# Input projection re-tiled from twelve 448-column blocks to ten 512-column blocks plus a 256-column tail, with K and V columns moved first and attention started one block pair earlier

A Trainium2 kernel in raw Bass, reviewed for correctness before it was run.

## The reference

~~~python
import jax, jax.numpy as jnp
from jax import lax
import numpy as np
D_MODEL = 2048
BATCH = 1
SEQ = 256
DEPTH = 1
CHUNK = 64
WINDOW = 128
WINDOW_CHUNKS = WINDOW // CHUNK
ATTN_WIDTH = D_MODEL // 2
ATTN_HEAD_DIM = 64
ATTN_HEADS = ATTN_WIDTH // ATTN_HEAD_DIM
ATTN_KV_HEADS = max(1, ATTN_HEADS // 8)
ATTN_KV_WIDTH = ATTN_KV_HEADS * ATTN_HEAD_DIM
RET_WIDTH = D_MODEL - ATTN_WIDTH
RET_HEADS = 4
RET_HEAD_DIM = RET_WIDTH // RET_HEADS
D_MIX = ATTN_WIDTH + RET_WIDTH
D_FF = ((8 * D_MODEL // 3 + 255) // 256) * 256
ROPE_BASE = 10000.0
EPS = 1e-6
IN_SPLITS = (ATTN_WIDTH, ATTN_KV_WIDTH, ATTN_KV_WIDTH, RET_WIDTH, RET_WIDTH, RET_WIDTH, RET_WIDTH)
D_IN = sum(IN_SPLITS)
kernel_name = 'hybrid_swa_sink_retention_macaron'
def rms_norm(x, w):
    xf = x.astype(jnp.float32)
    y = xf * lax.rsqrt(jnp.mean(xf * xf, axis=-1, keepdims=True) + EPS)
    return (y * w.astype(jnp.float32)).astype(x.dtype)
def swiglu(h, w_gate, w_up, w_down):
    return (jax.nn.silu(h @ w_gate) * (h @ w_up)) @ w_down
def chunk_shift(t, j):
    if j == 0:
        return t
    return jnp.concatenate([jnp.zeros_like(t[:, :j]), t[:, :-j]], axis=1)
def sliding_window_sink_attention(q, k, v, sinks):
    b, s, hq, dh = q.shape
    hkv = k.shape[2]
    g = hq // hkv
    nc = s // CHUNK
    qc = q.reshape(b, nc, CHUNK, hkv, g, dh)
    kc = k.reshape(b, nc, CHUNK, hkv, dh)
    vc = v.reshape(b, nc, CHUNK, hkv, dh)
    offsets = list(range(WINDOW_CHUNKS - 1, -1, -1))
    kb = jnp.concatenate([chunk_shift(kc, j) for j in offsets], axis=2)
    vb = jnp.concatenate([chunk_shift(vc, j) for j in offsets], axis=2)
    chunk_idx = jnp.arange(nc)
    valid = jnp.concatenate(
        [jnp.broadcast_to((chunk_idx >= j)[:, None], (nc, CHUNK)) for j in offsets], axis=1)
    logits = jnp.einsum('bnqhgd,bnkhd->bnhgqk', qc, kb).astype(jnp.float32) * (dh ** -0.5)
    logits = jnp.where(valid[None, :, None, None, None, :], logits, -jnp.inf)
    sink = jnp.broadcast_to(sinks.astype(jnp.float32).reshape(hkv, g)[None, None, :, :, None, None],
                            logits.shape[:-1] + (1,))
    probs = jax.nn.softmax(jnp.concatenate([logits, sink], axis=-1), axis=-1)[..., :-1]
    out = jnp.einsum('bnhgqk,bnkhd->bnqhgd', probs.astype(v.dtype), vb)
    return out.reshape(b, s, hq * dh)
def rotary(t):
    s, d = t.shape[1], t.shape[-1]
    inv_freq = ROPE_BASE ** (-jnp.arange(0, d, 2, dtype=jnp.float32) / d)
    ang = jnp.arange(s, dtype=jnp.float32)[:, None] * inv_freq[None, :]
    cos, sin = jnp.cos(ang)[None, :, None, :], jnp.sin(ang)[None, :, None, :]
    t1, t2 = t[..., : d // 2], t[..., d // 2:]
    return jnp.concatenate([t1 * cos - t2 * sin, t1 * sin + t2 * cos], axis=-1)
def multiscale_retention(q, k, v):
    b, s, h, dk = q.shape
    dv = v.shape[-1]
    nc = s // CHUNK
    log_gamma = jnp.log(1.0 - 2.0 ** (-5.0 - jnp.arange(h, dtype=jnp.float32)))
    n = jnp.arange(CHUNK, dtype=jnp.float32)
    diff = n[:, None] - n[None, :]
    dmat = jnp.where(diff >= 0, jnp.exp(log_gamma[:, None, None] * jnp.maximum(diff, 0.0)), 0.0)
    xi = jnp.exp(log_gamma[:, None] * (n + 1.0))
    zeta = jnp.exp(log_gamma[:, None] * (CHUNK - 1.0 - n))
    gamma_c = jnp.exp(log_gamma * CHUNK)
    qc = q.reshape(b, nc, CHUNK, h, dk)
    kc = k.reshape(b, nc, CHUNK, h, dk)
    vc = v.reshape(b, nc, CHUNK, h, dv)
    scores = jnp.einsum('bnchd,bnmhd->bnhcm', qc, kc) * dmat[None, None]
    inner = jnp.einsum('bnhcm,bnmhe->bnche', scores, vc)
    qs = qc.transpose(1, 0, 3, 2, 4)
    ks = (kc.transpose(1, 0, 3, 2, 4)) * zeta[None, None, :, :, None]
    vs = vc.transpose(1, 0, 3, 2, 4)
    def step(state, inp):
        qi, ki, vi = inp
        cross = jnp.einsum('bhcd,bhde->bhce', qi, state) * xi[None, :, :, None]
        state = gamma_c[None, :, None, None] * state + jnp.einsum('bhcd,bhce->bhde', ki, vi)
        return state, cross
    state0 = jnp.zeros((b, h, dk, dv), jnp.float32)
    _, cross = lax.scan(step, state0, (qs, ks, vs))
    cross = cross.transpose(1, 0, 3, 2, 4)
    return (inner + cross).reshape(b, s, h, dv)
def head_group_mixer(h, w_in, attn_sinks, ret_gn_w, w_out):
    b, s, _ = h.shape
    p = h @ w_in
    bounds = list(np.cumsum(IN_SPLITS)[:-1])
    a_q, a_k, a_v, r_q, r_k, r_v, r_g = jnp.split(p, bounds, axis=-1)
    attn_out = sliding_window_sink_attention(
        a_q.reshape(b, s, ATTN_HEADS, ATTN_HEAD_DIM),
        a_k.reshape(b, s, ATTN_KV_HEADS, ATTN_HEAD_DIM),
        a_v.reshape(b, s, ATTN_KV_HEADS, ATTN_HEAD_DIM),
        attn_sinks)
    rq = rotary(r_q.astype(jnp.float32).reshape(b, s, RET_HEADS, RET_HEAD_DIM))
    rk = rotary(r_k.astype(jnp.float32).reshape(b, s, RET_HEADS, RET_HEAD_DIM)) * (RET_HEAD_DIM ** -0.5)
    rv = r_v.astype(jnp.float32).reshape(b, s, RET_HEADS, RET_HEAD_DIM)
    ro = multiscale_retention(rq, rk, rv)
    mu = jnp.mean(ro, axis=-1, keepdims=True)
    var = jnp.mean(jnp.square(ro - mu), axis=-1, keepdims=True)
    ro = ((ro - mu) * lax.rsqrt(var + EPS)).reshape(b, s, RET_WIDTH) * ret_gn_w.astype(jnp.float32)
    ret_out = (jax.nn.silu(r_g.astype(jnp.float32)) * ro).astype(h.dtype)
    return jnp.concatenate([attn_out, ret_out], axis=-1) @ w_out
def setup_inputs(seed: int = 0) -> dict:
    key = jax.random.key(seed)
    ks = jax.random.split(key, 16)
    def normal(k, shape, scale):
        return jax.random.normal(k, shape, jnp.float32) * scale
    return {
        'x': normal(ks[0], (BATCH, SEQ, D_MODEL), 1.0),
        'norm_ffn1_w': 1.0 + normal(ks[1], (DEPTH, D_MODEL), 0.02),
        'ffn1_w_gate': normal(ks[2], (DEPTH, D_MODEL, D_FF), D_MODEL ** -0.5),
        'ffn1_w_up': normal(ks[3], (DEPTH, D_MODEL, D_FF), D_MODEL ** -0.5),
        'ffn1_w_down': normal(ks[4], (DEPTH, D_FF, D_MODEL), D_FF ** -0.5),
        'norm_mix_w': 1.0 + normal(ks[5], (DEPTH, D_MODEL), 0.02),
        'w_in': normal(ks[6], (DEPTH, D_MODEL, D_IN), D_MODEL ** -0.5),
        'attn_sinks': normal(ks[7], (DEPTH, ATTN_HEADS), 1.0),
        'ret_gn_w': 1.0 + normal(ks[8], (DEPTH, RET_WIDTH), 0.02),
        'w_out': normal(ks[9], (DEPTH, D_MIX, D_MODEL), D_MIX ** -0.5),
        'norm_ffn2_w': 1.0 + normal(ks[10], (DEPTH, D_MODEL), 0.02),
        'ffn2_w_gate': normal(ks[11], (DEPTH, D_MODEL, D_FF), D_MODEL ** -0.5),
        'ffn2_w_up': normal(ks[12], (DEPTH, D_MODEL, D_FF), D_MODEL ** -0.5),
        'ffn2_w_down': normal(ks[13], (DEPTH, D_FF, D_MODEL), D_FF ** -0.5),
        'norm_final_w': 1.0 + normal(ks[14], (D_MODEL,), 0.02),
    }
def reference(x, norm_ffn1_w, ffn1_w_gate, ffn1_w_up, ffn1_w_down, norm_mix_w, w_in, attn_sinks,
              ret_gn_w, w_out, norm_ffn2_w, ffn2_w_gate, ffn2_w_up, ffn2_w_down, norm_final_w):
    for l in range(DEPTH):
        x = x + 0.5 * swiglu(rms_norm(x, norm_ffn1_w[l]), ffn1_w_gate[l], ffn1_w_up[l], ffn1_w_down[l])
        x = x + head_group_mixer(rms_norm(x, norm_mix_w[l]), w_in[l], attn_sinks[l], ret_gn_w[l], w_out[l])
        x = x + 0.5 * swiglu(rms_norm(x, norm_ffn2_w[l]), ffn2_w_gate[l], ffn2_w_up[l], ffn2_w_down[l])
    return rms_norm(x, norm_final_w)
_drawn_inputs = setup_inputs
def setup_inputs(seed=0):
    import zlib
    import numpy as np
    out = dict(_drawn_inputs(seed))
    spreads = {}
    factors = {'norm_ffn1_w': 5.322,
     'norm_mix_w': 3.399,
     'attn_sinks': 171.817,
     'ret_gn_w': 64.432,
     'norm_ffn2_w': 32.869,
     'norm_final_w': 21.64}
    for name, (base, spread) in spreads.items():
        noise = np.random.default_rng([zlib.crc32(name.encode()), seed]).standard_normal(out[name].shape)
        drawn = base * np.exp(spread * noise) if base else spread * noise
        out[name] = __import__('jax').numpy.asarray(drawn.astype(out[name].dtype))
    for name, factor in factors.items():
        out[name] = (out[name] * factor).astype(out[name].dtype)
    return out
~~~

## The kernel before

This version passed the check below.

Parts that the change does not touch are left out, as marked.

~~~python
from contextlib import ExitStack
import numpy as np
import concourse.bass as bass
from concourse import mybir
P = 128
D = 2048
SEQ = 256
T = SEQ // P
KT = D // P
F = 5632
W = 512
NF = F // W
ND = D // W
D_IN = 5376
WI = 448
NI = D_IN // WI
CH = 64
HD = 64
KV = 2
QUAD = 4
NQ = 16 // QUAD
RH = 4
RD = 256
A_K, A_V, R_Q, R_V, R_G = 1024, 1152, 1280, 3328, 4352
EPS = 1e-6
RAW = 4
LEAD = 4
HALF = 2 * W
G_FFN = [0, 3 * NF + NI + 4]
G_IN = 3 * NF
G_OUT = G_IN + NI
HALVES = 8 * (G_FFN[1] + 3 * NF)
X_FFN = [2, 2 + 4 * NF + 8]
X_OUT = 2 + 4 * NF
FFN1, MIX, FFN2, FINAL = range(4)
PAIRS = KT // 2
LATE = 2
SQ = 32
TURNED = 8
XT_PIECES = [(0, 2), (2, 4), (4, 8), (8, 12), (12, 16)]
XT_PIECE_OF_PAIR = [next(i for i, (a, b) in enumerate(XT_PIECES) if a <= 2 * p < b) for p in range(PAIRS)]
EARLY = 2
ALU = mybir.AluOpType
ACT = mybir.ActivationFunctionType
AX = mybir.AxisListType
# ... lines 46 to 48 left out
def build(nc, x_d, xT_d, norms_d, g1, u1, d1, w_in, sinks_d, gn_d, w_out, g2, u2, d2, fw_d, ident_d, cos_d, sin_d,
          decay_d, out_d):
    ffn_w = [(g1, u1, d1), (g2, u2, d2)]
    with ExitStack() as ctx:
        def sb(name, shape, dt=F32, stack=ctx):
            return stack.enter_context(nc.sbuf_tensor(name, shape, dt))
        def sem(name):
            return ctx.enter_context(nc.semaphore(name))
# ... lines 57 to 90 left out
        with ExitStack() as ffn:
            hT_hi = sb("hT_hi", [P, 4, SEQ], F32R, ffn)
            hT_lo = sb("hT_lo", [P, 4, SEQ], F32R, ffn)
            sg = sb("sg", [P, T, W], F32, ffn)
            h = sb("h", [P, T, W], F32, ffn)
        q_in = sb("q_in", [P, T, QUAD * HD])
        qT_full = sb("qT", [P, T, QUAD * P])
        qT = qT_full[0:HD, :, :]
        kT_all = sb("kT_all", [HD, KV, T, 2, P])
        v_all = sb("v_all", [P, KV, T, 2, HD])
        kT = sb("kT", [HD, T, 2, P])
        v = sb("v", [P, T, 2, HD])
        probs = sb("probs", [P, T, QUAD, P])
        probsT = sb("probsT", [P, T, QUAD * P])
        att = sb("att", [P, T, QUAD * HD])
        sb("off_line", [P, 32])
        attT_hi = sb("attT_hi", [P, KT // 2, SEQ], F32R)
        attT_lo = sb("attT_lo", [P, KT // 2, SEQ], F32R)
        last_hT_hi, last_hT_lo = attT_hi[:, 0:4, :], attT_lo[:, 0:4, :]
        rot_a = q_in[:].rearrange("p t (q c) -> p t q c", q=2)
        rot_b = qT_full[:, 0, :].rearrange("p (t q c) -> p t q c", t=T, q=2)
        rqT = probs[:].rearrange("p t h c -> p (t h c)")[:, 0:2 * SEQ].rearrange("p (k s) -> p k s", k=2)
        rkT = probs[:].rearrange("p t h c -> p (t h c)")[:, 2 * SEQ:4 * SEQ].rearrange("p (k s) -> p k s", k=2)
        scores = probsT[:, 0, 0:3 * P]
        y_raw = probsT[:, 1, :].rearrange("p (t c) -> p t c", t=T)
        y = att
        xT_raw = proj[:].rearrange("p t c -> p (t c)")[:, 0:KT * SEQ].rearrange("p (k s) -> p k s", k=KT)
        final_w = proj[:, 0, 0:D]
        normed = proj[:, :, D:2 * D]
        ps = ctx.enter_context(nc.psum_tensor("ps", [P, 8, W], F32))
        B_GATE, B_UP, B_DOWN = 0, 2, 4
# ... lines 122 to 197 left out
        def f32(ap):
            return ap.bitcast(F32)
        def rot_view(half, head):
            qk = proj[:, :, R_Q:R_V].rearrange("p t (q h d) -> p t q h d", q=2, h=RH)
            return qk[:, :, :, head, half * (RD // 2):(half + 1) * (RD // 2)]
        @block.sync
        def _(sp):
            def load(g, s, src, width=W):
                if not (isinstance(g, int) and g == 0):
                    sp.wait_ge(lo_ready, 8 * g + 2 * s - 6)
                dst = raw[:, s, :].rearrange("p (k c) -> p k c", k=4)[:, :, 0:width]
                sp.dma_start(dst, src).then_inc(raw_loaded[s], 16)
            def rows(w, r0, c0, width=W):
                return w[bass.ds(r0, 4 * P), bass.ds(c0, width)].rearrange("(k p) c -> p k c", p=P)
            def load_ffn_in(f, g, i, loaded=0):
# ... lines 213 to 219 left out
            def load_ffn(f):
                load_ffn_in(f, G_FFN[f], 0, RAW * (f == 0))
                if f == 0:
                    for t, t_d in ((sinks, sinks_d), (gn_w, gn_d), (cos, cos_d), (sin, sin_d), (decay, decay_d)):
                        sp.dma_start(t[:], t_d).then_inc(mix_consts, 16)
                else:
                    sp.wait_ge(retT_lo_ready, RH)
                    sp.dma_start(final_w, fw_d.partition_broadcast(P)).then_inc(fw_loaded, 16)
                with sp.Fori(1, NF) as i:
                    g = 3 * i + (G_FFN[f] - 1)
# ... lines 230 to 233 left out
            for i in range(2):
                sp.dma_start(raw[:, 0, i * HALF:(i + 1) * HALF].rearrange("p (k c) -> p k c", k=2),
                             g1[2 * P * i:2 * P * (i + 1), 0:W].rearrange("(k p) c -> p k c", p=P)
                             ).then_inc((first_half_loaded, raw_loaded[0])[i], 16)
            for s in range(1, RAW):
                kt0, kt1 = XT_PIECES[s + 1]
                sp.dma_start(xT_raw[:, kt0:kt1, :], xT_d[:, kt0:kt1, :]).then_inc(xT_loaded[s + 1], 16)
                load(0, s, rows(g1, 4 * P * s, 0))
            for n in range(ND):
                cols = slice(n * W, (n + 1) * W)
                sp.dma_start(x[:, :, cols], xv[:, :, cols]).then_inc(x_loaded[n], 16)
            sp.dma_start(ident[:], ident_d).then_inc(ident_loaded, 16)
            load_ffn(0)
            with sp.Fori(0, NI) as b:
                for s in range(4):
                    load(b + G_IN, s, rows(w_in, 4 * P * s, b * WI, WI), WI)
            for part in range(2):
                for n in range(ND):
                    for u in range(2):
                        s = 2 * (n % 2) + u
                        load(G_OUT + 2 * part + n // 2, s, rows(w_out, D // 2 * part + 4 * P * u, n * W))
            load_ffn(1)
            ov = out_d.rearrange("(t p) c -> p t c", p=P)
            for t in range(T):
                for n in range(ND):
                    sp.wait_ge(out_ready[t], n + 1)
                    sp.dma_start(ov[:, t, n * W:(n + 1) * W], normed[:, t, n * W:(n + 1) * W]).then_inc(stored, 16)
            sp.wait_ge(stored, 16 * T * ND)
        @block.tensor
        def _(pe):
            def half(g, k, a_hi, a_lo, kt, bank, first, last, width=W):
                pe.wait_ge(lo_ready, 8 * g + (k + 1))
                for j in range(2):
                    for t in range(T):
# ... lines 268 to 272 left out
                        mm = pe.matmul(out, xl, wh, start=False, stop=last and j == 1)
                mm.then_inc(half_used, 1)
            def early_half(k):
                pe.wait_ge(hi_ready, k + 1)
# ... lines 277 to 288 left out
                for j in range(2):
                    for t in range(T):
                        mm = pe.matmul(outs[t], xT_lo[:, 2 * k + j, t * P:(t + 1) * P], w_hi[:, k % LEAD, j, :],
                                       start=False, stop=False)
                mm.then_inc(half_used, 1)
            def turn(bank, col, src):
                return pe.transpose(ps[0:src.shape[1], bank, col:col + P], src, ident[:])
            def turn_x(norm, p):
# ... lines 297 to 312 left out
                for j in range(2):
                    for t in range(T):
                        kt = 2 * p + j
                        mm = turn(bank, j * SEQ + t * P, x[:, t, kt * P:(kt + 1) * P])
                mm.then_inc(xT_turned, 1)
            def wide(norm, g, bank):
                for k in range(8):
                    if norm == FFN1 and bank == B_GATE and k < EARLY:
# ... lines 321 to 327 left out
            def turn_last_h(f):
                pe.wait_ge(h_ready, 2 * (NF * f + NF - 1) + 2)
                for b in range(2):
                    for j in range(2):
                        for t in range(T):
                            mm = turn(B_GATE + b, j * SEQ + t * P, h[:, t, (2 * b + j) * P:(2 * b + j + 1) * P])
                    mm.then_inc(hT_turned, 1)
            def down(f, g, i, last=False):
                pe.wait_ge(hT_lo_ready, 2 * (NF * f + i) + 2)
# ... lines 337 to 343 left out
            def last_down(f, g):
# ... lines 345 to 358 left out
                for t in range(T):
                    for n in range(ND - LATE, ND):
                        if t == 0:
                            pe.wait_ge(x_added, 4 * i + (X_FFN[f] + n - 1))
                        for kt in range(4):
# ... lines 364 to 370 left out
                            mm = pe.matmul(out, xl, wh, start=False, stop=kt == 3)
                        mm.then_inc(last_done, 1)
            def ffn(f):
                norm = (FFN1, FFN2)[f]
# ... lines 375 to 388 left out
                last_down(f, G_FFN[f] + 3 * NF - 1)
            def logits(quad):
                pe.wait_ge(kT_ready, 3)
                pe.wait_ge(qT_ready, quad)
                pe.wait_ge(kT_in_ready, quad)
                for t in range(T):
                    for hh in range(QUAD):
                        for c in range(2):
                            n = CH if t == 0 and c == 0 else 2 * CH
                            mm = pe.matmul(ps[c * CH:(c + 1) * CH, B_DOWN + 2 + t, hh * P:hh * P + n],
                                           qT[:, t, hh * P + c * CH:hh * P + (c + 1) * CH],
                                           kT[:, t, c, 0:n], start=True, stop=True)
                mm.then_inc(logits_ready, 1)
            def weigh(quad):
                pe.wait_ge(probsT_a, quad)
                pe.wait_ge(probsT_b, quad)
                pe.wait_ge(v_in_ready, quad)
                for t in range(T):
                    for hh in range(QUAD):
                        for c in range(2):
                            col = (t * QUAD + hh) * HD
                            mm = pe.matmul(ps[c * CH:(c + 1) * CH, B_DOWN + 2, col:col + HD],
                                           probsT[:, t, hh * P + c * CH:hh * P + (c + 1) * CH],
                                           v[:, t, c, :], start=True, stop=True)
                mm.then_inc(pv_done, 1)
            def in_projection():
                def pair(i, quad=None):
                    for e in range(2):
                        pe.wait_ge(proj_ready, 2 * i + (e + 1))
                        for k in range(8):
                            if quad is None and e == 0:
                                pe.wait_ge(xT_lo_ready, PAIRS * MIX + k + 1)
                            if quad is not None and (e, k) == (0, 3):
                                pe.wait_ge(attT_lo_ready, quad)
                            half(2 * i + (G_IN + e), k, xT_hi, xT_lo, 2 * k, B_GATE + 2 * e, k == 0, k == 7, WI)
                            if quad is not None and (e, k) == (0, 1):
                                pe.wait_ge(kT_ready, 3)
                                pe.wait_ge(q_in_ready, quad)
                                for t in range(T):
                                    for hh in range(QUAD):
                                        mm = turn(B_DOWN + t, hh * P, q_in[:, t, hh * HD:(hh + 1) * HD])
                                mm.then_inc(q_turned, 1)
                            if quad is not None and (e, k) == (0, 3):
                                logits(quad)
                            if quad is not None and (e, k) == (1, 0):
                                pe.wait_ge(probs_ready, quad)
                                for t in range(T):
                                    for hh in range(QUAD):
                                        mm = turn(B_DOWN + t, hh * P, probs[:, t, hh, :])
                                mm.then_inc(probs_turned, 1)
                            if quad is not None and (e, k) == (1, 2):
                                weigh(quad)
                            if quad is not None and (e, k) == (1, 5):
                                pe.wait_ge(att_ready, quad)
                                for k2 in range(2):
                                    for t in range(T):
                                        mm = turn(B_DOWN + 3, k2 * SEQ + t * P, att[:, t, k2 * P:(k2 + 1) * P])
                                mm.then_inc(att_turned, 1)
                with pe.Fori(0, 2) as i:
                    pair(i)
                pe.wait_ge(proj_ready, 2 + 3)
                for g in range(KV):
                    for t in range(T):
                        mm = turn(B_DOWN, (g * T + t) * P, proj[:, t, A_K + g * HD:A_K + (g + 1) * HD])
                mm.then_inc(k_turned, 1)
                with pe.Fori(1, NQ + 1) as quad:
                    pair(quad + 1, quad)
            def retention_start(hd):
                pe.wait_ge(rot, 6 * (hd + 1))
                pe.wait_ge(proj_ready, 2 + NI)
                if hd:
                    pe.wait_ge(rqT_ready, hd)
                    pe.wait_ge(rkT_ready, hd)
                for qk in range(2):
                    for dt in range(2):
                        for t in range(T):
                            c0 = R_Q + qk * RH * RD + hd * RD + dt * P
                            mm = turn(B_GATE + qk, dt * SEQ + t * P, proj[:, t, c0:c0 + P])
                mm.then_inc(rqk_turned, 1)
            def retention_scores(hd):
                pe.wait_ge(rqT_ready, hd + 1)
# ... lines 470 to 472 left out
                for m in range(T):
                    for dt in range(2):
                        mm = pe.matmul(ps[:, B_UP, 2 * P * m:2 * P * m + SEQ - m * P], rkT[:, dt, m * P:(m + 1) * P],
                                       rqT[:, dt, m * P:SEQ], start=dt == 0, stop=dt == 1)
                mm.then_inc(scores_done, 1)
            def retention_out(hd):
                pe.wait_ge(scores_ready, hd + 1)
                if hd:
                    pe.wait_ge(y_raw_ready, T * hd)
                for t in range(T):
                    for m in range(t + 1):
                        c0 = 2 * P * m + (t - m) * P
                        mm = pe.matmul(ps[:, B_UP + 1, t * RD:(t + 1) * RD], scores[:, c0:c0 + P],
                                       proj[:, m, R_V + hd * RD:R_V + (hd + 1) * RD], start=m == 0, stop=m == t)
                mm.then_inc(ret_done, 1)
            def retention_turn(hd):
                pe.wait_ge(y_ready, hd + 1)
                for k2 in range(2):
                    for t in range(T):
                        mm = turn(B_UP, k2 * SEQ + t * P, y[:, t, k2 * P:(k2 + 1) * P])
                mm.then_inc(y_turned, 1)
            def warm_up(products):
                for _ in range(products):
# ... lines 496 to 528 left out
        def _(act):
            def split(g, k, first=False):
# ... lines 531 to 538 left out
                dst = w_hi[:, k % LEAD, :, :].rearrange("p k c -> p (k c)")
                act.activation(dst, raw[:, s, (k % 2) * HALF:(k % 2 + 1) * HALF], ACT.Copy).then_inc(hi_ready, 1)
            def position(g, k):
                if not (isinstance(g, int) and 8 * g + k + LEAD >= HALVES):
                    split(g, k + LEAD)
# ... lines 544 to 566 left out
            def silu(f, g, i):
                act.wait_ge(half_used, 8 * g + 8)
                for t in range(T):
                    if not (isinstance(i, int) and f == 0):
                        act.wait_ge(h_ready, 2 * i + (T * NF * f + t - 1))
                    act.activation(sg[:, t, :], ps[:, B_GATE + t, :], ACT.Silu,
                                   scale=rstd[:, (FFN1, FFN2)[f], t:t + 1]).then_inc(silu_done, 1)
            def hT(f, i, dst=hT_hi, bank=B_DOWN):
                for b in range(2):
                    act.wait_ge(hT_turned, 2 * i + (T * NF * f + b + 1))
                    act.activation(dst[:, 2 * b:2 * b + 2, :].rearrange("p k s -> p (k s)"), ps[:, bank + b, :],
                                   ACT.Copy).then_inc(hT_hi_ready, 1)
            def ffn(f):
                g0 = G_FFN[f]
# ... lines 581 to 606 left out
                for k in range(8):
                    position(g, k)
                    if f == 0:
                        if k in (3, 5):
                            xT(MIX, k - 3)
                            xT(MIX, k - 2)
                            squares(MIX, (k - 3) // 2)
                        if k == 7:
                            for p in range(4, PAIRS):
                                xT(MIX, p)
                            for n in (2, 3):
                                squares(MIX, n)
                    elif k in (2, 3):
                        squares(FINAL, k - 2)
            def proj_out(b, bank):
                act.wait_ge(half_used, 8 * b + (8 * G_IN + 8))
                for t in range(T):
                    a = act.activation(proj[:, t, bass.ds(b * WI, WI)], ps[:, bank + t, 0:WI], ACT.Copy,
                                       scale=rstd[:, MIX, t:t + 1])
                a.then_inc(proj_ready, 1)
            def in_pair(i, j=None):
                for k in range(16):
                    position(2 * i + G_IN, k)
                    if k == 7:
                        proj_out(2 * i, B_GATE)
                    if k == 15:
                        proj_out(2 * i + 1, B_UP)
                    if j is None:
                        continue
                    if k == 1:
                        act.wait_ge(q_turned, j + 1)
                        act.activation(qT.rearrange("p t c -> p (t c)"),
                                       ps[0:HD, B_DOWN:B_DOWN + 2, :].rearrange("p t c -> p (t c)"),
                                       ACT.Copy).then_inc(qT_ready, 1)
                    if k == 4:
                        act.wait_ge(neg_m_ready, j + 1)
# ... lines 643 to 651 left out
                    if k == 8:
                        act.wait_ge(probs_turned, j + 1)
                        act.activation(probsT[:, 0, :], ps[:, B_DOWN, :], ACT.Copy).then_inc(probsT_a, 1)
                    if k == 13:
                        act.wait_ge(att_turned, j + 1)
                        act.activation(attT_hi[:, bass.ds(2 * j, 2), :], ps[:, B_DOWN + 3, :].rearrange(
                            "p (k s) -> p k s", k=2), ACT.Copy).then_inc(attT_hi_ready, 1)
            act.dma_start(norms[:], norms_d).then_inc(norms_loaded, 16)
            for i in range(2):
                kt0, kt1 = XT_PIECES[i]
                act.dma_start(xT_raw[:, kt0:kt1, :], xT_d[:, kt0:kt1, :]).then_inc(xT_loaded[i], 16)
            act.sem_inc(proj_ready, 2)
            act.wait_ge(zeros_ready, 1)
            act.activation(warm[:], junk[:, 0, 0:2], ACT.Copy)
            for k in range(LEAD):
                split(0, k, first=True)
                if k == 0:
                    act.wait_ge(norms_loaded, 16)
                xT(FFN1, k)
            ffn(0)
            act.wait_ge(rstd_ready, MIX + 1)
            with act.Fori(0, 2) as i:
                in_pair(i)
            with act.Fori(0, NQ) as j:
                in_pair(j + 2, j)
            for q in range(32):
                if q % 4 == 1 and 5 <= q <= 17:
                    hd = q // 4 - 1
                    act.wait_ge(y_turned, hd + 1)
                    for k2 in range(2):
                        a = act.activation(xT_hi[:, 8 + 2 * hd + k2, :], ps[:, B_UP, k2 * SEQ:(k2 + 1) * SEQ],
                                           ACT.Copy, scale=gn_w[:, 2 * hd + k2:2 * hd + k2 + 1])
                    a.then_inc(retT_hi_ready, 1)
                position(G_OUT, q)
                if q % 4 == 0 and q < 16:
                    hd = q // 4
                    act.wait_ge(rqk_turned, hd + 1)
                    act.activation(rqT.rearrange("p k s -> p (k s)"), ps[:, B_GATE, :],
                                   ACT.Copy).then_inc(rqT_ready, 1)
                    gate = proj[:, :, R_G + hd * RD:R_G + (hd + 1) * RD]
                    if hd == 0:
                        act.wait_ge(proj_ready, 2 + NI)
                    act.activation(gate, gate, ACT.Silu).then_inc(gate_ready, 1)
                if q % 4 == 0 and 4 <= q <= 16:
# ... lines 696 to 708 left out
            def scale_first(n):
                yb = normed[:, 0, n * W:(n + 1) * W]
                act.activation(yb, yb, ACT.Copy, scale=rstd[:, FINAL, 0:1]).then_inc(out_ready[0], 1)
            def late_square(t, i):
                act.wait_ge(x_final, LATE * t + i + 1)
# ... lines 714 to 723 left out
        def _(dve):
            def split(g, k):
# ... lines 726 to 728 left out
                dve.tensor_tensor(w_lo[:, k % LEAD, :, :].rearrange(flat),
                                  raw[:, k // 2, (k % 2) * HALF:(k % 2 + 1) * HALF],
                                  f32(w_hi[:, k % LEAD, :, :].rearrange(flat)), ALU.subtract).then_inc(lo_ready, 1)
            def position(g, k):
                if not (isinstance(g, int) and 8 * g + k + LEAD >= HALVES):
                    split(g, k + LEAD)
# ... lines 735 to 759 left out
            def turn_h(f, i, part):
# ... lines 761 to 770 left out
                if part == TURNED - 1:
                    m.then_inc(hT_turned, 2)
            def hT(f, i, hi=hT_hi, lo=hT_lo, bank=B_DOWN):
                for b in range(2):
                    dve.wait_ge(hT_hi_ready, 2 * i + (T * NF * f + b + 1))
# ... lines 776 to 785 left out
            def ffn(f):
# ... lines 787 to 816 left out
                for k in range(8 if f == 0 else 2 * (ND - LATE)):
# ... lines 818 to 830 left out
                    if f == 0 and k == 7:
                        xT(MIX, 4)
                        xT(MIX, 5)
                        position(g, k)
                        xT(MIX, 6)
                        xT(MIX, 7)
                        mean_square(MIX)
            def weigh_final(t, n):
                cols = slice(n * W, (n + 1) * W)
                if t == 0 and n < ND - LATE:
                    dve.wait_ge(x_added, X_FFN[1] + 4 * (NF - 1) + n + 1)
                dve.tensor_tensor(normed[:, t, cols], x[:, t, cols], final_w[:, cols],
                                  ALU.mult).then_inc(x_weighted, 1)
            def in_pair(i, j=None):
                for k in range(16):
                    position(2 * i + G_IN, k)
                    if j is None:
                        continue
                    if k == 3:
                        dve.wait_ge(logits_ready, j + 1)
                        first = ps[0:CH, B_DOWN + 2, :].rearrange("p (h c) -> p h c", h=QUAD)
                        dve.memset(first[:, :, CH:2 * CH], -3.0e38).then_inc(soft, 1)
                        dve.wait_ge(soft, 4 * j + 1)
                        dve.tensor_reduce(lmax[:], ps[:, B_DOWN + 2:B_DOWN + 4, :].rearrange(
                            "p t (h c) -> p (t h) c", h=QUAD), AX.X, ALU.max).then_inc(soft, 1)
                        dve.wait_ge(soft, 4 * j + 2)
                        dve.scalar_tensor_tensor(out=neg_m[:], in0=lmax[:], scalar=-HD ** -0.5,
                                                 in1=neg_sinks[:, bass.ds(8 * j, 8)], op0=ALU.mult,
                                                 op1=ALU.min).then_inc(neg_m_ready, 1)
                        dve.wait_ge(neg_m_ready, j + 1)
                        dve.tensor_tensor(sink_m[:], sinks[:, bass.ds(8 * j, 8)], neg_m[:],
                                          ALU.add).then_inc(sink_m_ready, 1)
                    if k == 8:
# ... lines 864 to 867 left out
                        dve.wait_ge(probs_turned, j + 1)
                        dve.tensor_copy(probsT[:, 1, :], ps[:, B_DOWN + 1, :]).then_inc(probsT_b, 1)
                    if k == 10:
                        dve.wait_ge(pv_done, j + 1)
# ... lines 872 to 876 left out
                    if k == 13:
                        dve.wait_ge(attT_hi_ready, j + 1)
                        dve.tensor_tensor(attT_lo[:, bass.ds(2 * j, 2), :],
                                          ps[:, B_DOWN + 3, :].rearrange("p (k s) -> p k s", k=2),
                                          f32(attT_hi[:, bass.ds(2 * j, 2), :]),
                                          ALU.subtract).then_inc(attT_lo_ready, 1)
            dve.memset(junk[:], 0.0).then_inc(zeros_ready, 1)
            dve.sem_inc(x_added, X_FFN[0])
            dve.sem_inc(attT_lo_ready, 1)
            for k in range(LEAD):
                split(0, k)
                if k == 0:
                    dve.wait_ge(norms_loaded, 16)
                xT(FFN1, k)
            ffn(0)
            dve.wait_ge(mix_consts, 16 * 5)
            dve.tensor_scalar(neg_sinks[:], sinks[:], -1.0, None, ALU.mult).then_inc(neg_sinks_ready, 1)
            with dve.Fori(0, 2) as i:
                in_pair(i)
            dve.wait_ge(k_turned, 1)
            dve.wait_ge(kT_zeroed, 1)
            turned = ps[0:HD, B_DOWN, :].rearrange("p (g t c) -> p g t c", g=KV, t=T)
            dve.tensor_copy(kT_all[:, :, :, 1, :], turned).then_inc(kT_ready, 1)
            dve.tensor_copy(kT_all[:, :, :, 0, 0:CH], turned[:, :, :, 0:CH]).then_inc(kT_ready, 1)
            dve.tensor_copy(kT_all[:, :, 1, 0, CH:2 * CH], turned[:, :, 0, CH:2 * CH]).then_inc(kT_ready, 1)
            dve.wait_ge(neg_sinks_ready, 1)
            with dve.Fori(0, NQ) as j:
                in_pair(j + 2, j)
            for q in range(32):
                if q % 4 == 1 and 5 <= q <= 17:
                    hd = q // 4 - 1
                    dve.wait_ge(retT_hi_ready, hd + 1)
                    for k2 in range(2):
                        a = dve.scalar_tensor_tensor(
                            out=xT_lo[:, 8 + 2 * hd + k2, :], in0=ps[:, B_UP, k2 * SEQ:(k2 + 1) * SEQ],
                            scalar=gn_w[:, 2 * hd + k2:2 * hd + k2 + 1], in1=f32(xT_hi[:, 8 + 2 * hd + k2, :]),
                            op0=ALU.mult, op1=ALU.subtract)
                    a.then_inc(retT_lo_ready, 1)
                position(G_OUT, q)
                if q % 4 == 3:
                    add(G_OUT, q, q // 4 % ND, 1.0)
                if q % 4 == 0 and q < 16:
                    hd = q // 4
                    dve.wait_ge(rqk_turned, hd + 1)
                    dve.tensor_copy(rkT.rearrange("p k s -> p (k s)"), ps[:, B_GATE + 1, :]).then_inc(rkT_ready, 1)
                if q % 4 == 2 and q < 16:
                    hd = q // 4
# ... lines 924 to 958 left out
            for n in range(ND):
                yb = normed[:, 1, n * W:(n + 1) * W]
                dve.tensor_scalar(yb, yb, rstd[:, FINAL, 1:2], None, ALU.mult).then_inc(out_ready[1], 1)
        @block.gpsimd
        def _(pool):
            def rsqrt_of_norm(norm, t0=0, t1=T):
                pool.wait_ge(ms_ready, norm + t0 + 1)
                pool.tensor_tensor(rstd[:, norm, t0:t1], ms_eps[:, norm, t0:t1], minus_half[:, t0:t1],
                                   ALU.pow).then_inc(rstd_ready, 1)
            def stage(j):
                again = not isinstance(j, int)
                if again:
                    pool.wait_ge(q_turned, j)
                    pool.wait_ge(v_in_ready, j)
                pool.tensor_copy(q_in[:], proj[:, :, bass.ds(j * QUAD * HD, QUAD * HD)]).then_inc(q_in_ready, 1)
                if again:
                    pool.wait_ge(logits_ready, j)
                else:
                    pool.wait_ge(kT_ready, 3)
                pool.wait_ge(q_in_ready, j + 1)
                pool.tensor_copy(kT[:], kT_all[:, bass.ds(j // 2, 1), :, :, :].rearrange(
                    "p g t v c -> p (g t) v c")).then_inc(kT_in_ready, 1)
                if again:
                    pool.wait_ge(pv_done, j)
                pool.wait_ge(kT_in_ready, j + 1)
                pool.tensor_copy(v[:], v_all[:, bass.ds(j // 2, 1), :, :, :].rearrange(
                    "p g t v c -> p (g t) v c")).then_inc(v_in_ready, 1)
            def rotate(hd):
# ... lines 987 to 999 left out
            def rsqrt_of_head(hd):
                pool.wait_ge(mv_ready, T * (hd + 1))
                pool.tensor_scalar(var_eps[:, hd, :], mv[:, hd, :, 1], EPS, None, ALU.add).then_inc(var_eps_ready, 1)
                pool.wait_ge(var_eps_ready, hd + 1)
                pool.tensor_tensor(gn_rstd[:, hd, :], var_eps[:, hd, :], minus_half[:], ALU.pow).then_inc(gn_ready, 1)
            pool.memset(minus_half[:], -0.5).then_inc(half_const, 1)
            pool.wait_ge(half_const, 1)
            rsqrt_of_norm(FFN1)
            rsqrt_of_norm(MIX)
            pool.wait_ge(rstd_ready, MIX + 1)
            pool.memset(kT_all[:, :, 0, 0, CH:2 * CH], 0.0).then_inc(kT_zeroed, 1)
            pool.wait_ge(kT_zeroed, 1)
            pool.memset(v_all[CH:P, :, 0, 0, :], 0.0).then_inc(v_ready, 1)
            pool.wait_ge(proj_ready, 2 + 3)
            pool.wait_ge(v_ready, 1)
            vals = proj[:, :, A_V:R_Q].rearrange("p t (g d) -> p g t d", g=KV)
            pool.tensor_copy(v_all[:, :, :, 1, :], vals).then_inc(v_ready, 1)
            pool.wait_ge(v_ready, 2)
            pool.tensor_copy(v_all[0:CH, :, :, 0, :], vals[0:CH]).then_inc(v_ready, 1)
            pool.wait_ge(v_ready, 3)
            pool.tensor_copy(v_all[CH:P, :, 1, 0, :], vals[CH:P, :, 0, :]).then_inc(v_ready, 1)
            pool.wait_ge(v_ready, 4)
            stage(0)
            with pool.Fori(1, NQ) as j:
                stage(j)
            pool.wait_ge(v_in_ready, NQ)
            pool.wait_ge(proj_ready, 2 + 8)
            pool.wait_ge(mix_consts, 16 * 5)
            pool.wait_ge(logits_ready, NQ)
            for hd in range(RH):
                rotate(hd)
            for hd in range(RH):
                rsqrt_of_head(hd)
            rsqrt_of_norm(FFN2)
            for t in range(T):
                rsqrt_of_norm(FINAL, t, t + 1)
def constants():
    inv = np.float32(10000.0) ** (-np.arange(0, RD, 2, dtype=np.float32) / np.float32(RD))
    ang = np.arange(SEQ, dtype=np.float32)[:, None] * inv.astype(np.float32)[None, :]
    by_token = [f(ang).astype(np.float32).reshape(T, P, RD // 2).transpose(1, 0, 2) for f in (np.cos, np.sin)]
    log_gamma = np.log(1.0 - 2.0 ** (-5.0 - np.arange(RH, dtype=np.float64)))
    n = np.arange(SEQ)
    dist = n[None, :] - n[:, None]
    full = np.where(dist >= 0, np.exp(log_gamma[:, None, None] * np.maximum(dist, 0)), 0.0) * RD ** -0.5
    tiles = np.concatenate([full[:, 0:P, :], full[:, P:SEQ, P:SEQ]], axis=2)
    return {"ident": np.eye(P, dtype=np.float32), "cos": by_token[0], "sin": by_token[1],
            "decay": tiles.transpose(1, 0, 2).astype(np.float32)}
def kernel(**inputs):
    import concourse.bacc as bacc
    from concourse.bass_utils import run_bass_kernel_spmd
    a = {k: np.asarray(v) for k, v in inputs.items()}
    def by_feature(w, n):
        return w.reshape(n, P).T
    arrays = {
        "x": a["x"].reshape(SEQ, D),
        "xT": a["x"].reshape(SEQ, KT, P).transpose(2, 1, 0),
        "norms": np.stack([by_feature(a[k], KT) for k in ("norm_ffn1_w", "norm_mix_w", "norm_ffn2_w")], axis=1),
        "g1": a["ffn1_w_gate"][0], "u1": a["ffn1_w_up"][0], "d1": a["ffn1_w_down"][0],
        "w_in": a["w_in"][0],
        "sinks": np.broadcast_to(a["attn_sinks"].reshape(1, NQ, 1, QUAD), (P, NQ, T, QUAD)).reshape(P, -1),
        "gn": by_feature(a["ret_gn_w"], 8),
        "w_out": a["w_out"][0],
        "g2": a["ffn2_w_gate"][0], "u2": a["ffn2_w_up"][0], "d2": a["ffn2_w_down"][0],
        "fw": a["norm_final_w"],
        **constants(),
    }
    nc = bacc.Bacc("TRN2", target_bir_lowering=False, num_devices=1)
    feed, args = {}, []
    for name, arr in arrays.items():
        arr = np.ascontiguousarray(arr)
        feed[f"in_{name}"] = arr
        args.append(nc.dram_tensor(f"in_{name}", arr.shape, mybir.dt.from_np(arr.dtype), kind="ExternalInput").ap())
    out = nc.dram_tensor("out", (SEQ, D), F32, kind="ExternalOutput").ap()
# ... lines 1073 to 1076 left out
~~~

## The change

The input projection is cut into full 512-column blocks, so each matmul fills a PSUM bank and there are eleven weight groups instead of twelve. The columns of `w_in` are reordered on the host so that K, V and the first quad of query heads all lie in block 0. The K transposes and the `kT_all` copies then fit inside the first block pair, and the four attention quads overlap pairs 1 to 4. The remaining 256 columns run as a single block on the gate banks before retention.

~~~diff
--- before.py
+++ after.py
@@ -11,18 +11,18 @@
 W = 512
 NF = F // W
 ND = D // W
 D_IN = 5376
-WI = 448
-NI = D_IN // WI
+NI = 1 + D_IN // W
+W_LAST = D_IN % W
 CH = 64
 HD = 64
 KV = 2
 QUAD = 4
 NQ = 16 // QUAD
 RH = 4
 RD = 256
-A_K, A_V, R_Q, R_V, R_G = 1024, 1152, 1280, 3328, 4352
+A_K, A_V, A_Q, R_Q, R_V, R_G = 0, 128, 256, 1280, 3328, 4352
 EPS = 1e-6
 RAW = 4
 LEAD = 4
 HALF = 2 * W
@@ -102,9 +102,8 @@
         v = sb("v", [P, T, 2, HD])
         probs = sb("probs", [P, T, QUAD, P])
         probsT = sb("probsT", [P, T, QUAD * P])
         att = sb("att", [P, T, QUAD * HD])
-        sb("off_line", [P, 32])
         attT_hi = sb("attT_hi", [P, KT // 2, SEQ], F32R)
         attT_lo = sb("attT_lo", [P, KT // 2, SEQ], F32R)
         last_hT_hi, last_hT_lo = attT_hi[:, 0:4, :], attT_lo[:, 0:4, :]
         rot_a = q_in[:].rearrange("p t (q c) -> p t q c", q=2)
@@ -243,11 +242,13 @@
                 cols = slice(n * W, (n + 1) * W)
                 sp.dma_start(x[:, :, cols], xv[:, :, cols]).then_inc(x_loaded[n], 16)
             sp.dma_start(ident[:], ident_d).then_inc(ident_loaded, 16)
             load_ffn(0)
-            with sp.Fori(0, NI) as b:
+            with sp.Fori(0, NI - 1) as b:
                 for s in range(4):
-                    load(b + G_IN, s, rows(w_in, 4 * P * s, b * WI, WI), WI)
+                    load(b + G_IN, s, rows(w_in, 4 * P * s, b * W))
+            for s in range(4):
+                load(G_OUT - 1, s, rows(w_in, 4 * P * s, (NI - 1) * W, W_LAST), W_LAST)
             for part in range(2):
                 for n in range(ND):
                     for u in range(2):
                         s = 2 * (n % 2) + u
@@ -419,9 +420,16 @@
                             if quad is None and e == 0:
                                 pe.wait_ge(xT_lo_ready, PAIRS * MIX + k + 1)
                             if quad is not None and (e, k) == (0, 3):
                                 pe.wait_ge(attT_lo_ready, quad)
-                            half(2 * i + (G_IN + e), k, xT_hi, xT_lo, 2 * k, B_GATE + 2 * e, k == 0, k == 7, WI)
+                            half(2 * i + (G_IN + e), k, xT_hi, xT_lo, 2 * k, B_GATE + 2 * e, k == 0, k == 7)
+                            if quad is None and (e, k) == (1, 2):
+                                pe.wait_ge(proj_ready, 2 + 1)
+                                for g in range(KV):
+                                    for t in range(T):
+                                        mm = turn(B_DOWN, (g * T + t) * P,
+                                                  proj[:, t, A_K + g * HD:A_K + (g + 1) * HD])
+                                mm.then_inc(k_turned, 1)
                             if quad is not None and (e, k) == (0, 1):
                                 pe.wait_ge(kT_ready, 3)
                                 pe.wait_ge(q_in_ready, quad)
                                 for t in range(T):
@@ -443,17 +451,14 @@
                                 for k2 in range(2):
                                     for t in range(T):
                                         mm = turn(B_DOWN + 3, k2 * SEQ + t * P, att[:, t, k2 * P:(k2 + 1) * P])
                                 mm.then_inc(att_turned, 1)
-                with pe.Fori(0, 2) as i:
-                    pair(i)
-                pe.wait_ge(proj_ready, 2 + 3)
-                for g in range(KV):
-                    for t in range(T):
-                        mm = turn(B_DOWN, (g * T + t) * P, proj[:, t, A_K + g * HD:A_K + (g + 1) * HD])
-                mm.then_inc(k_turned, 1)
+                pair(0)
                 with pe.Fori(1, NQ + 1) as quad:
-                    pair(quad + 1, quad)
+                    pair(quad, quad)
+                pe.wait_ge(proj_ready, 2 + NI - 2)
+                for k in range(8):
+                    half(G_OUT - 1, k, xT_hi, xT_lo, 2 * k, B_GATE, k == 0, k == 7, W_LAST)
             def retention_start(hd):
                 pe.wait_ge(rot, 6 * (hd + 1))
                 pe.wait_ge(proj_ready, 2 + NI)
                 if hd:
@@ -617,12 +622,12 @@
                             for n in (2, 3):
                                 squares(MIX, n)
                     elif k in (2, 3):
                         squares(FINAL, k - 2)
-            def proj_out(b, bank):
+            def proj_out(b, bank, width=W):
                 act.wait_ge(half_used, 8 * b + (8 * G_IN + 8))
                 for t in range(T):
-                    a = act.activation(proj[:, t, bass.ds(b * WI, WI)], ps[:, bank + t, 0:WI], ACT.Copy,
+                    a = act.activation(proj[:, t, bass.ds(b * W, width)], ps[:, bank + t, 0:width], ACT.Copy,
                                        scale=rstd[:, MIX, t:t + 1])
                 a.then_inc(proj_ready, 1)
             def in_pair(i, j=None):
                 for k in range(16):
@@ -669,12 +674,14 @@
                     act.wait_ge(norms_loaded, 16)
                 xT(FFN1, k)
             ffn(0)
             act.wait_ge(rstd_ready, MIX + 1)
-            with act.Fori(0, 2) as i:
-                in_pair(i)
+            in_pair(0)
             with act.Fori(0, NQ) as j:
-                in_pair(j + 2, j)
+                in_pair(j + 1, j)
+            for k in range(8):
+                position(G_OUT - 1, k)
+            proj_out(NI - 1, B_GATE, W_LAST)
             for q in range(32):
                 if q % 4 == 1 and 5 <= q <= 17:
                     hd = q // 4 - 1
                     act.wait_ge(y_turned, hd + 1)
@@ -843,8 +850,16 @@
                                   ALU.mult).then_inc(x_weighted, 1)
             def in_pair(i, j=None):
                 for k in range(16):
                     position(2 * i + G_IN, k)
+                    if j is None and k == 11:
+                        dve.wait_ge(k_turned, 1)
+                        dve.wait_ge(kT_zeroed, 1)
+                        turned = ps[0:HD, B_DOWN, :].rearrange("p (g t c) -> p g t c", g=KV, t=T)
+                        dve.tensor_copy(kT_all[:, :, :, 1, :], turned).then_inc(kT_ready, 1)
+                        dve.tensor_copy(kT_all[:, :, :, 0, 0:CH], turned[:, :, :, 0:CH]).then_inc(kT_ready, 1)
+                        dve.tensor_copy(kT_all[:, :, 1, 0, CH:2 * CH],
+                                        turned[:, :, 0, CH:2 * CH]).then_inc(kT_ready, 1)
                     if j is None:
                         continue
                     if k == 3:
                         dve.wait_ge(logits_ready, j + 1)
@@ -890,19 +905,14 @@
                 xT(FFN1, k)
             ffn(0)
             dve.wait_ge(mix_consts, 16 * 5)
             dve.tensor_scalar(neg_sinks[:], sinks[:], -1.0, None, ALU.mult).then_inc(neg_sinks_ready, 1)
-            with dve.Fori(0, 2) as i:
-                in_pair(i)
-            dve.wait_ge(k_turned, 1)
-            dve.wait_ge(kT_zeroed, 1)
-            turned = ps[0:HD, B_DOWN, :].rearrange("p (g t c) -> p g t c", g=KV, t=T)
-            dve.tensor_copy(kT_all[:, :, :, 1, :], turned).then_inc(kT_ready, 1)
-            dve.tensor_copy(kT_all[:, :, :, 0, 0:CH], turned[:, :, :, 0:CH]).then_inc(kT_ready, 1)
-            dve.tensor_copy(kT_all[:, :, 1, 0, CH:2 * CH], turned[:, :, 0, CH:2 * CH]).then_inc(kT_ready, 1)
+            in_pair(0)
             dve.wait_ge(neg_sinks_ready, 1)
             with dve.Fori(0, NQ) as j:
-                in_pair(j + 2, j)
+                in_pair(j + 1, j)
+            for k in range(8):
+                position(G_OUT - 1, k)
             for q in range(32):
                 if q % 4 == 1 and 5 <= q <= 17:
                     hd = q // 4 - 1
                     dve.wait_ge(retT_hi_ready, hd + 1)
@@ -969,9 +979,9 @@
                 again = not isinstance(j, int)
                 if again:
                     pool.wait_ge(q_turned, j)
                     pool.wait_ge(v_in_ready, j)
-                pool.tensor_copy(q_in[:], proj[:, :, bass.ds(j * QUAD * HD, QUAD * HD)]).then_inc(q_in_ready, 1)
+                pool.tensor_copy(q_in[:], proj[:, :, bass.ds(j * QUAD * HD + A_Q, QUAD * HD)]).then_inc(q_in_ready, 1)
                 if again:
                     pool.wait_ge(logits_ready, j)
                 else:
                     pool.wait_ge(kT_ready, 3)
@@ -1009,11 +1019,11 @@
             pool.wait_ge(rstd_ready, MIX + 1)
             pool.memset(kT_all[:, :, 0, 0, CH:2 * CH], 0.0).then_inc(kT_zeroed, 1)
             pool.wait_ge(kT_zeroed, 1)
             pool.memset(v_all[CH:P, :, 0, 0, :], 0.0).then_inc(v_ready, 1)
-            pool.wait_ge(proj_ready, 2 + 3)
+            pool.wait_ge(proj_ready, 2 + 1)
             pool.wait_ge(v_ready, 1)
-            vals = proj[:, :, A_V:R_Q].rearrange("p t (g d) -> p g t d", g=KV)
+            vals = proj[:, :, A_V:A_Q].rearrange("p t (g d) -> p g t d", g=KV)
             pool.tensor_copy(v_all[:, :, :, 1, :], vals).then_inc(v_ready, 1)
             pool.wait_ge(v_ready, 2)
             pool.tensor_copy(v_all[0:CH, :, :, 0, :], vals[0:CH]).then_inc(v_ready, 1)
             pool.wait_ge(v_ready, 3)
@@ -1022,9 +1032,9 @@
             stage(0)
             with pool.Fori(1, NQ) as j:
                 stage(j)
             pool.wait_ge(v_in_ready, NQ)
-            pool.wait_ge(proj_ready, 2 + 8)
+            pool.wait_ge(proj_ready, 2 + 7)
             pool.wait_ge(mix_consts, 16 * 5)
             pool.wait_ge(logits_ready, NQ)
             for hd in range(RH):
                 rotate(hd)
@@ -1054,9 +1064,9 @@
         "x": a["x"].reshape(SEQ, D),
         "xT": a["x"].reshape(SEQ, KT, P).transpose(2, 1, 0),
         "norms": np.stack([by_feature(a[k], KT) for k in ("norm_ffn1_w", "norm_mix_w", "norm_ffn2_w")], axis=1),
         "g1": a["ffn1_w_gate"][0], "u1": a["ffn1_w_up"][0], "d1": a["ffn1_w_down"][0],
-        "w_in": a["w_in"][0],
+        "w_in": np.concatenate([a["w_in"][0][:, 1024:1280], a["w_in"][0][:, 0:1024], a["w_in"][0][:, 1280:]], axis=1),
         "sinks": np.broadcast_to(a["attn_sinks"].reshape(1, NQ, 1, QUAD), (P, NQ, T, QUAD)).reshape(P, -1),
         "gn": by_feature(a["ret_gn_w"], 8),
         "w_out": a["w_out"][0],
         "g2": a["ffn2_w_gate"][0], "u2": a["ffn2_w_up"][0], "d2": a["ffn2_w_down"][0],
~~~

## The check

The check is the build for the chip, then a run in the instruction-level simulator with its race detector on. The run must end, and the outputs must be finite and agree with the reference within bounds. The ways it can end:

A. it passes
B. a data race: two accesses to the same memory (SBUF, PSUM or DRAM) that nothing orders, a PSUM bank conflict among them
C. a semaphore race: a wait that different increments can meet, or an increment or clear that is not ordered with a wait and can change what the wait sees
D. deadlock or hang: instructions wait on each other for ever, whether the build finds the cycle, the simulator stops, or the run times out
E. NaN or inf turns up in an output or on the way
F. wrong values: finite, but they differ from the reference by more than the check allows
G. a read of memory that was never written or still holds another tile's data, or an access out of bounds
H. the build refuses the kernel: no space, an operand or instruction that the hardware rules do not allow, or a check of the builder such as low-precision accumulation
I. the chip stops the program with an error

## The review, before the run

**Group numbering.** `NI` is 11, `G_IN` 33, `G_OUT` 44, `G_FFN[1]` 48. The SP loop loads groups 33 to 42 and the tail loads group `G_OUT - 1` = 43. ACT and DVE each run `in_pair(0)`, four `in_pair(j + 1, j)` and eight tail positions, so the ring of halves stays contiguous into `position(G_OUT, q)`. Safe.

**Accumulator banks.** `proj_ready` starts at 2. Pair i waits for `2 * i + (e + 1)`, which is the evacuation of the block two earlier. The tail reuses `B_GATE` after block 8 and waits for `2 + NI - 2` = 11, which is nine blocks out. `retention_start` waits for 13, and the tail's `proj_out(NI - 1, B_GATE, W_LAST)` supplies it. Safe.

**Tail data.** The load fills 256 of each 512 raw columns. The split also converts stale columns, which are initialised, and `half(..., W_LAST)` is told the narrow width. Safe.

**K transposes.** They read `proj` columns 0 to 127, from block 0, after `pe.wait_ge(proj_ready, 2 + 1)`. That wait implies ACT passed `rstd_ready`, which follows DVE's last FFN1 work, so `B_DOWN` is free. DVE waits for `k_turned` after position 11. PE turns after half 10, so there is no cycle. The first q turn waits for `kT_ready` 3 before it rewrites the bank. Safe.

**V, rotation, removed pad.** V is columns 128 to 255, in block 0. Rotation needs columns below 3328, and `2 + 7` covers 3584. By the visible shapes, the mixer buffers ahead of `attT_hi` take 25600 bytes per partition against 16384 for the released FFN buffers. Dropping `off_line` therefore creates no overlap.

**Query staging on Pool.** This place deserves the least trust. Pool formerly waited for `2 + 3`, three 448-column blocks, which covered every query column. It now waits only for `2 + 1`, so block 0, columns 0 to 511. `stage(0)` reads columns 256 to 511 and is covered.

`stage(1)` reads `proj[:, :, 512:768]`, which lies in block 1. Its only waits before the copy are `pool.wait_ge(q_turned, j)` and `pool.wait_ge(v_in_ready, j)`, both with j = 1. The second is Pool's own count.

`q_turned` 1 comes from PE in pair 1 at (e, k) = (0, 1). By then PE has waited for `proj_ready` >= 3 (block 0 only), for `lo_ready` through half 17 counted from the start of pair 0, for `kT_ready` 3 and for `q_in_ready` 1. The wait for `proj_ready` 4 comes only at e = 1 of that pair.

ACT makes half 17 at position 13 of `in_pair(0)`. `proj_out(2 * i + 1, B_UP)`, which writes columns 512 to 1023, runs after position 15. DVE's `kT_ready` comes from position 11, so it does not carry the write either.

`qT_ready` would carry it, because ACT issues that copy after `proj_out(1)`. It first reaches Pool through `logits_ready`, and Pool waits for that after the `q_in` copy. No chain orders ACT's write of block 1 before Pool's read.

Timing probably hides this. PE runs two more halves and eight transposes while ACT does one split and two evacuations. However, ACT's position 14 can stall on a raw load before that evacuation, so the order is not guaranteed. A happens-before detector should report the pair even if the values come out right.

Later stages are ordered: `stage(2)` reads 768 to 1023 after PE waited for 5, and `stage(3)` reads 1024 to 1279 after 7.

**Numerics and layout.** The host concatenation matches `A_K`, `A_V`, `A_Q`, and `A_Q` is added in `stage`. The arithmetic is unchanged.

A 14%, B 76%, C 2%, D 2%, E 1%, F 3%, G 1%, H 1%, I 0%

Forecast: B

## The result

The version failed with a data race.

~~~text
RaceCondition: Single-core race (core 0)
READ(proj) without proper synchronization with prior op WRITE(proj) which is Activation instruction #383, but this READ is only synchronized with Activation instructions through #380.
Prior Instruction I-4264 : ACT Activation wait:S[half_used]>=280 out=[dt.float32@proj_set+512:[[10752, 128], [1, 512]]] in=[dt.float32@ps_set+1024:[[4096, 128], [1, 512]], 0, dt.float32@rstd_set+2:[[8, 128], [1, 1]], 0] func=ActivationFunctionType.Copy 
Current Instruction I-6151 :  PL TensorCopy out=[dt.float32@q_in_set:[[512, 128], [1, 512]]] in=[dt.float32@proj_set:R[Pool_tmp_6160][[10752, 128], [5376, 2], [1, 256]]]  update:S[q_in_ready]++1
~~~

## The repair

A later version passed the same check. Against the failing version:

~~~diff
--- before.py
+++ after.py
@@ -972,18 +972,19 @@
         @block.gpsimd
         def _(pool):
             def rsqrt_of_norm(norm, t0=0, t1=T):
                 pool.wait_ge(ms_ready, norm + t0 + 1)
                 pool.tensor_tensor(rstd[:, norm, t0:t1], ms_eps[:, norm, t0:t1], minus_half[:, t0:t1],
                                    ALU.pow).then_inc(rstd_ready, 1)
             def stage(j):
                 again = not isinstance(j, int)
                 if again:
+                    pool.wait_ge(proj_ready, j + (2 + 1))
                     pool.wait_ge(q_turned, j)
                     pool.wait_ge(v_in_ready, j)
                 pool.tensor_copy(q_in[:], proj[:, :, bass.ds(j * QUAD * HD + A_Q, QUAD * HD)]).then_inc(q_in_ready, 1)
                 if again:
                     pool.wait_ge(logits_ready, j)
                 else:
                     pool.wait_ge(kT_ready, 3)
                 pool.wait_ge(q_in_ready, j + 1)
                 pool.tensor_copy(kT[:], kT_all[:, bass.ds(j // 2, 1), :, :, :].rearrange(
~~~

## Why

**What the message names.** The writer is an ACT Copy with `wait:S[half_used]>=280`. In `proj_out` the wait is `8 * b + (8 * G_IN + 8)`, which is 272 + 8b, so b is 1. The output at `proj_set+512` and the input at `ps_set+1024`, bank 2, agree. This is the first (t = 0) copy of `proj_out(2 * i + 1, B_UP)` in the straight-line `in_pair(0)`. It writes `proj` columns 512 to 1023.

The reader is Pool's copy into `q_in` in `stage`, with a register offset, so it lies inside `pool.Fori(1, NQ)`. The register value is not printed. The arithmetic leaves j = 1. That trip reads columns 512 to 767, since `j * QUAD * HD + A_Q` is 512. Trip 2 also reads block 1 (768 to 1023), but it is ordered, as shown below.

**The cause.** Before the change, Pool waited once for `2 + 3`. Three 448-column blocks cover 1344 columns, which held Q, K and V, so no trip of `stage` needed its own wait on `proj`. The change lowers that wait to `pool.wait_ge(proj_ready, 2 + 1)`. This covers one 512-column block: K, V and quad 0. Quads 1 to 3 now come from later blocks, and `stage` gained no wait for them.

On trip 1 the copy waits only for `q_turned` 1 and for Pool's own `v_in_ready`. PE raises `q_turned` in pair 1 at (e, k) = (0, 1). Up to there it has waited for `proj_ready` 3, which is the initial 2 plus block 0, and for `lo_ready` 282. The wait for `proj_ready` 4 comes only at e = 1.

Half 281 (counted from 0) is made by ACT at position 13 of `in_pair(0)`. Positions 14 and 15 and then `proj_out(1, B_UP)` follow. If each position is one counted ACT instruction, position 13 is #380 and the write is #383, which is what the message says. The body of ACT's `split` is partly left out, so this match is an inference.

Trips 2 and 3 are safe. `q_turned` 2 and 3 come after PE's waits for `proj_ready` 5 and 7, while the reads need only 4 and 5.

**The repair.** It is one line: `pool.wait_ge(proj_ready, j + (2 + 1))`. On trip 1 it waits for 4, which is the initial 2 plus blocks 0 and 1. ACT attaches the increment to the last copy of the block (t = 1) and issues the two copies in order. The wait therefore covers the named write and the t = 1 copy, which the missing wait left equally open.

This is a true producer wait, so it cures the fault and does not merely silence the check. On trips 2 and 3 it asks for 5 and 6, which `q_turned` already implies, so there it adds nothing.

It closes no cycle. ACT evacuates block 1 before its first wait for `q_turned`, and that evacuation does not need Pool's second staging. The repaired version passed.

**What did not need mending.** The K transposes at (1, 2), the `kT_all` copies after position 11, the 256-column tail, `2 + 7`, the removed `off_line` and the reordered `w_in` all stand unchanged in the version that passed.

**Not settled.** The run stopped at the race, so it does not show whether the copy took stale data in the simulator's timing.

## On a chip

It could do harm on a chip: the Trainium skill's page "Trainium Architecture — The Big Picture" says the engines run in parallel and that unsynchronised access to the same memory is a real hazard. If Pool ran first, by the code the queries of quad 1 would come from the old bytes of `proj`, which for t = 0 are the transposed input left by `xT_raw`. PE's two halves and eight transposes probably give ACT time to finish first, so the harm may be rare; not run on a chip.

## The review in hindsight

The review was right about the letter, the buffer, the trip and the missing edge. The deciding step was to ask what `q_turned` 1 implies rather than whether some wait stands before the copy. It listed what PE had waited for by (0, 1), noted that "The wait for `proj_ready` 4 comes only at e = 1 of that pair", and placed ACT's half 17 at position 13, ahead of the evacuation after position 15. The message's "only synchronized with Activation instructions through #380" fits that count.

It also tested two other possible chains. `kT_ready` comes too early, and `qT_ready` first reaches Pool on that trip through `logits_ready`, which is waited for after the copy. It cleared trips 2 and 3 with numbers.

It correctly kept likely timing apart from order, and did not let the probable slack argue for a pass. No real flaw shows in the part that decided the forecast.

## What to carry to other kernels

When a producer wait is lowered so that a consumer may start earlier, list every later read that the old, larger wait was covering, and give each the count its own columns need. For each loop trip, work out the highest producer count that its waits imply through other engines; a semaphore that protects the destination buffer need not say anything about the source. Check the first trip separately, since here later trips were ordered by higher counts of `q_turned`, while its first count implied too little.
